# Feed-forward weight streaming: the second weight row is loaded in two halves with separate semaphores, and the GpSimd block-sum order is derived from estimated readiness

A Trainium2 kernel in raw Bass, reviewed for correctness before it was run.

## The reference

~~~python
import jax
import jax.numpy as jnp
from jax import lax
import numpy as np
D_MODEL = 1024
BATCH = 1
SEQ = 256
DEPTH = 1
DEC_BATCH = 1
DEC_SEQ = 512
PAST_LEN = 128
RET_HEADS = 8
RET_DK = 64
RET_DV = 64
RET_WIDTH = RET_HEADS * RET_DV
RET_CHUNK = 128
ROPE_BASE = 10000.0
HG_HEADS = 4
HG_DK = 128
HG_DV = 128
HG_KDIM = HG_HEADS * HG_DK
HG_WIDTH = HG_HEADS * HG_DV
HG_CHUNK = 64
HG_SUB = 8
D_FF = 2816
CONV_W = 3
EPS = 1e-6
IN_SPLITS = (RET_HEADS * RET_DK, RET_HEADS * RET_DK, RET_WIDTH, RET_WIDTH,
             HG_KDIM, HG_KDIM, HG_KDIM, HG_WIDTH, HG_WIDTH, D_MODEL, D_MODEL)
D_IN = 2 * RET_HEADS * RET_DK + 2 * RET_WIDTH + 3 * HG_KDIM + 2 * HG_WIDTH + 2 * D_MODEL
F32 = jnp.float32
kernel_name = "hybrid_retention_hgrn2_convffn_encoder"
def rmsnorm(x, w):
    xf = x.astype(F32)
    y = xf * lax.rsqrt(jnp.mean(xf * xf, axis=-1, keepdims=True) + EPS)
    return (y * w.astype(F32)).astype(x.dtype)
def head_rms(o):
    return o * lax.rsqrt(jnp.mean(o * o, axis=-1, keepdims=True) + EPS)
def split_heads(t, n_heads):
    b, l, _ = t.shape
    return t.reshape(b, l, n_heads, -1).transpose(0, 2, 1, 3).astype(F32)
def merge_heads(t):
    b, h, l, d = t.shape
    return t.transpose(0, 2, 1, 3).reshape(b, l, h * d)
def to_chunks(t, c):
    b, h, l, d = t.shape
    return t.reshape(b, h, l // c, c, d)
def flip_seq(t):
    return jnp.flip(t, axis=2)
def rotary(x):
    l, d = x.shape[-2], x.shape[-1]
    half = d // 2
    inv_freq = ROPE_BASE ** (-jnp.arange(half, dtype=F32) / half)
    ang = jnp.arange(l, dtype=F32)[:, None] * inv_freq[None, :]
    cos, sin = jnp.cos(ang), jnp.sin(ang)
    x1, x2 = x[..., :half], x[..., half:]
    return jnp.concatenate([x1 * cos - x2 * sin, x1 * sin + x2 * cos], axis=-1)
def chunk_state_scan(decay, ds):
    def step(s, inp):
        a, d = inp
        return a * s + d, s
    _, prev = lax.scan(step, jnp.zeros(ds.shape[1:], ds.dtype), (decay, ds))
    return prev
def retention_dir(q, k, v, log_gamma, inclusive):
    C = RET_CHUNK
    qc, kc, vc = to_chunks(q, C), to_chunks(k, C), to_chunks(v, C)
    idx = jnp.arange(C, dtype=F32)
    lg = log_gamma[:, None, None]
    diff = idx[:, None] - idx[None, :]
    mask = (diff >= 0) if inclusive else (diff > 0)
    dmat = jnp.where(mask, jnp.exp(jnp.where(mask, diff, 0.0) * lg), 0.0)
    scores = jnp.einsum('bhnid,bhnjd->bhnij', qc, kc) * dmat[None, :, None]
    o_intra = jnp.einsum('bhnij,bhnje->bhnie', scores, vc)
    k_w = kc * jnp.exp((C - 1.0 - idx)[:, None] * lg)[None, :, None]
    ds = jnp.einsum('bhncd,bhnce->bhnde', k_w, vc)
    ds_n = jnp.moveaxis(ds, 2, 0)
    decay = jnp.broadcast_to(jnp.exp(C * log_gamma)[None, None, :, None, None],
                             (ds_n.shape[0], 1, ds_n.shape[2], 1, 1))
    prev = jnp.moveaxis(chunk_state_scan(decay, ds_n), 0, 2)
    q_w = qc * jnp.exp((idx + 1.0)[:, None] * lg)[None, :, None]
    o_cross = jnp.einsum('bhncd,bhnde->bhnce', q_w, prev)
    return (o_intra + o_cross).reshape(v.shape)
def hgrn2_dir(q, k, v, g):
    C, c = HG_CHUNK, HG_SUB
    ns = C // c
    qc, kc, vc, gc = [to_chunks(t, C) for t in (q, k, v, g)]
    b = jnp.cumsum(gc, axis=-2)
    b_last = b[..., -1:, :]
    ds = jnp.einsum('bhncd,bhnce->bhnde', kc * jnp.exp(b_last - b), vc)
    decay = jnp.swapaxes(jnp.moveaxis(jnp.exp(b_last), 2, 0), -1, -2)
    prev = jnp.moveaxis(chunk_state_scan(decay, jnp.moveaxis(ds, 2, 0)), 0, 2)
    o_cross = jnp.einsum('bhncd,bhnde->bhnce', qc * jnp.exp(b), prev)
    sh = qc.shape[:3] + (ns, c, qc.shape[-1])
    qs, ks, bs = qc.reshape(sh), kc.reshape(sh), b.reshape(sh)
    vs = vc.reshape(qc.shape[:3] + (ns, c, vc.shape[-1]))
    b_start = jnp.concatenate([jnp.zeros_like(bs[..., :1, -1:, :]), bs[..., :-1, -1:, :]],
                              axis=-3)
    q_t = qs * jnp.exp(bs - b_start)
    before = jnp.arange(C)[None, :] < (jnp.arange(ns) * c)[:, None]
    rel = b_start - b[..., None, :, :]
    k_t = kc[..., None, :, :] * jnp.where(before[:, :, None], jnp.exp(jnp.minimum(rel, 0.0)), 0.0)
    a_inter = jnp.einsum('bhnaid,bhnajd->bhnaij', q_t, k_t)
    o_inter = jnp.einsum('bhnaij,bhnje->bhnaie', a_inter, vc)
    tri = jnp.arange(c)[:, None] >= jnp.arange(c)[None, :]
    rel_d = bs[..., :, None, :] - bs[..., None, :, :]
    dec = jnp.where(tri[..., None], jnp.exp(jnp.minimum(rel_d, 0.0)), 0.0)
    a_diag = jnp.einsum('bhnaid,bhnajd,bhnaijd->bhnaij', qs, ks, dec)
    o_diag = jnp.einsum('bhnaij,bhnaje->bhnaie', a_diag, vs)
    o_sub = (o_inter + o_diag).reshape(vc.shape)
    return (o_cross + o_sub).reshape(v.shape)
def token_mixer(hn, w_in, lb, w_ret_norm, w_hg_norm, w_ret_up, w_hg_up, w_out):
    dt = hn.dtype
    proj = hn @ w_in
    offsets = np.cumsum(IN_SPLITS)[:-1].tolist()
    rq, rk, rv, rg, hq, hf_fwd, hf_bwd, hi, hg, ga, gb = jnp.split(proj, offsets, axis=-1)
    q = rotary(split_heads(rq, RET_HEADS))
    k = rotary(split_heads(rk, RET_HEADS)) * RET_DK ** -0.5
    v = split_heads(rv, RET_HEADS)
    log_gamma = jnp.log(1.0 - 2.0 ** (-5.0 - jnp.arange(RET_HEADS, dtype=F32)))
    o_ret = (retention_dir(q, k, v, log_gamma, True)
             + flip_seq(retention_dir(flip_seq(q), flip_seq(k), flip_seq(v), log_gamma, False)))
    ret = merge_heads(head_rms(o_ret)) * w_ret_norm.astype(F32) * jax.nn.silu(rg.astype(F32))
    q2 = jax.nn.silu(split_heads(hq, HG_HEADS))
    i2 = split_heads(hi, HG_HEADS)
    def forget(pre, lower):
        f = lower + (1.0 - lower) * jax.nn.sigmoid(pre.astype(F32))
        return split_heads(1.0 - f, HG_HEADS), split_heads(jnp.log(f), HG_HEADS)
    k_f, g_f = forget(hf_fwd, lb[0])
    k_b, g_b = forget(hf_bwd, lb[1])
    o_hg = (hgrn2_dir(q2, k_f, i2, g_f)
            + flip_seq(hgrn2_dir(flip_seq(q2), flip_seq(k_b), flip_seq(i2), flip_seq(g_b))))
    hgo = merge_heads(head_rms(o_hg)) * w_hg_norm.astype(F32) * jax.nn.silu(hg.astype(F32))
    merged = (jax.nn.sigmoid(ga.astype(F32)) * (ret.astype(dt) @ w_ret_up).astype(F32)
              + jax.nn.sigmoid(gb.astype(F32)) * (hgo.astype(dt) @ w_hg_up).astype(F32))
    return merged.astype(dt) @ w_out
def conv_ffn(hn, w_ffn_in, conv_w, conv_b, w_ffn_down):
    dt = hn.dtype
    u, v = jnp.split(hn @ w_ffn_in, 2, axis=-1)
    pad = CONV_W // 2
    up = jnp.pad(u, ((0, 0), (pad, pad), (0, 0)))
    L = u.shape[1]
    uc = conv_b
    for t in range(CONV_W):
        uc = uc + up[:, t:t + L] * conv_w[t]
    return (jax.nn.gelu(uc) * v).astype(dt) @ w_ffn_down
def encode(x, w_in, lower_bounds, w_ret_norm, w_hg_norm, w_ret_up, w_hg_up, w_out,
           norm_mix, norm_ffn, w_ffn_in, conv_w, conv_b, w_ffn_down, norm_final):
    lbs = jnp.cumsum(jax.nn.softmax(lower_bounds.astype(F32), axis=0), axis=0)
    h = x
    for l in range(DEPTH):
        h = h + token_mixer(rmsnorm(h, norm_mix[l]), w_in[l], lbs[l], w_ret_norm[l],
                            w_hg_norm[l], w_ret_up[l], w_hg_up[l], w_out[l])
        h = h + conv_ffn(rmsnorm(h, norm_ffn[l]), w_ffn_in[l], conv_w[l], conv_b[l],
                         w_ffn_down[l])
    return rmsnorm(h, norm_final)
def setup_inputs(seed: int = 0) -> dict:
    key = jax.random.key(seed)
    ks = jax.random.split(key, 16)
    def dense(k, shape, fan_in):
        return jax.random.normal(k, shape, F32) * fan_in ** -0.5
    def gain(k, shape):
        return 1.0 + 0.02 * jax.random.normal(k, shape, F32)
    return {
        "x_prompt": jax.random.normal(ks[0], (BATCH, SEQ, D_MODEL), F32),
        "x_sample": jax.random.normal(ks[1], (DEC_BATCH, DEC_SEQ, D_MODEL), F32),
        "w_in": dense(ks[2], (DEPTH, D_MODEL, D_IN), D_MODEL),
        "lower_bounds": 0.1 * jax.random.normal(ks[3], (DEPTH + 1, 2, HG_KDIM), F32),
        "w_ret_norm": gain(ks[4], (DEPTH, RET_WIDTH)),
        "w_hg_norm": gain(ks[5], (DEPTH, HG_WIDTH)),
        "w_ret_up": dense(ks[6], (DEPTH, RET_WIDTH, D_MODEL), RET_WIDTH),
        "w_hg_up": dense(ks[7], (DEPTH, HG_WIDTH, D_MODEL), HG_WIDTH),
        "w_out": dense(ks[8], (DEPTH, D_MODEL, D_MODEL), D_MODEL),
        "norm_mix": gain(ks[9], (DEPTH, D_MODEL)),
        "norm_ffn": gain(ks[10], (DEPTH, D_MODEL)),
        "w_ffn_in": dense(ks[11], (DEPTH, D_MODEL, 2 * D_FF), D_MODEL),
        "conv_w": dense(ks[12], (DEPTH, CONV_W, D_FF), CONV_W),
        "conv_b": 0.01 * jax.random.normal(ks[13], (DEPTH, D_FF), F32),
        "w_ffn_down": dense(ks[14], (DEPTH, D_FF, D_MODEL), D_FF),
        "norm_final": gain(ks[15], (D_MODEL,)),
    }
def reference(x_prompt, x_sample, w_in, lower_bounds, w_ret_norm, w_hg_norm, w_ret_up,
              w_hg_up, w_out, norm_mix, norm_ffn, w_ffn_in, conv_w, conv_b, w_ffn_down,
              norm_final):
    y_prompt = encode(x_prompt, w_in, lower_bounds, w_ret_norm, w_hg_norm, w_ret_up, w_hg_up,
                      w_out, norm_mix, norm_ffn, w_ffn_in, conv_w, conv_b, w_ffn_down,
                      norm_final)
    y_sample = encode(x_sample, w_in, lower_bounds, w_ret_norm, w_hg_norm, w_ret_up, w_hg_up,
                      w_out, norm_mix, norm_ffn, w_ffn_in, conv_w, conv_b, w_ffn_down,
                      norm_final)
    return (y_prompt, y_sample)
_drawn_inputs = setup_inputs
def setup_inputs(seed=0):
    import zlib
    import numpy as np
    out = dict(_drawn_inputs(seed))
    spreads = {}
    factors = {'lower_bounds': 8.0,
     'w_ret_norm': 28.754,
     'w_hg_norm': 27.09,
     'norm_mix': 3.305,
     'norm_ffn': 14.338,
     'conv_b': 39.736,
     'norm_final': 8.191}
    for name, (base, spread) in spreads.items():
        noise = np.random.default_rng([zlib.crc32(name.encode()), seed]).standard_normal(out[name].shape)
        drawn = base * np.exp(spread * noise) if base else spread * noise
        out[name] = jnp.asarray(drawn.astype(out[name].dtype))
    for name, factor in factors.items():
        out[name] = (out[name] * factor).astype(out[name].dtype)
    return out
~~~

## The kernel before

This version passed the check below.

Parts that the change does not touch are left out, as marked.

~~~python
from contextlib import ExitStack
import numpy as np
import concourse.bass as bass
from concourse import mybir
ALU = mybir.AluOpType
ACT = mybir.ActivationFunctionType
F32 = mybir.dt.float32
F32R = mybir.dt.float32r
U32 = mybir.dt.uint32
P = 128
D = 1024
KD = D // P
NS, NP = 512, 256
T = NS + NP
NT = T // P
GROUPS = ((0, NS), (NS, NP))
HEADS_R, DK_R = 8, 64
PAIRS = HEADS_R // 2
HEADS_H = 4
FF = 2816
NF = FF // P
EPS = 1e-6
STRIP = NS + 3 * P
UNIT = 1024
HALF = T // 2
HK = KD // 2
PIECE = UNIT // 2
U_MIX = 8
U_HG = U_MIX * HEADS_H
U_UP = U_HG + HEADS_H
U_O0 = U_UP + 3 * KD
U_O1 = U_O0 + 4
U_D = U_O1 + 4
UNITS = U_D
NQ = NF // 2
STAGES = ((0, 5, (0, 1)), (5, 9, (2, 3)), (9, 13, (4, 5)), (13, 17, (6, 7)), (17, 22, (8, 9, 10)))
A11, A12, S2, S1, S3, A22, S4 = range(7)
def taken(lo, hi):
    out = []
    for i in range(lo, hi):
        behind = i > lo
        if i == 0:
            out += [(0, A11), (0, A12), (1, A11), (1, A12), (0, S1), (0, S2), (0, S3)]
            continue
        if i == 1:
            out += [(0, A22), (0, S4), (1, S2), (1, S1), (1, S3)]
            continue
        out += [(i, A11)] + [(i - 1, A22)] * behind + [(i, A12)] + [(i - 1, S4)] * behind + [(i, S2), (i, S1), (i, S3)]
    return out + [(hi - 1, A22), (hi - 1, S4)]
DOWN = [(A11, A12, S2, S1, S3, S4, A22)] * 4 + [(A11, A12, S2, S1, S4, S3, A22)]
DEST = {A11: (0, 0), A12: (0, 0), S2: (0, 1), S1: (1, 1), S3: (1, 1), S4: (0, 1), A22: (1, 0)}
ON_A = (A11, S2, S3, A22)
def down_pair(q):
    return NF + q
ORD, PLACE, FREED, PIECES, SEQ, SUMMED = {}, {}, {}, {}, [], []
for _p in range(2 * U_D):
    FREED[_p] = (False, _p // 2 + 1)
_p = 2 * U_D
for _d, (_lo, _hi, _qs) in enumerate(STAGES):
    for _f in taken(_lo, _hi) + [(down_pair(_q), _x) for _x in DOWN[_d] for _q in _qs]:
        ORD[_f], PLACE[_f], PIECES[_p], FREED[_p] = len(ORD), _p, _f, (True, len(ORD) + 1)
        _p += 1
PLACES = _p
BASE = 2 * U_D
for _lo, _hi, _qs in STAGES:
    SEQ += list(range(_lo, _hi)) + [down_pair(_q) for _q in _qs]
    SUMMED += [(_i, _x) for _i in range(_lo, _hi) for _x in (S3, S2, S1, A22)]
    SUMMED += [(down_pair(_q), _x) for _xs in ((S3, S2), (S1,), (A22,)) for _q in _qs for _x in _xs]
LAST_Q = NQ - 1
def raw_of(j):
    return 2 if j == down_pair(LAST_Q) else SEQ.index(j) % 2
def loads_of(j):
    return sum(raw_of(i) == raw_of(j) for i in SEQ[:SEQ.index(j) + 1])
def sums_of(j):
    return sum(i > 0 and raw_of(i) == raw_of(j) for i in SEQ[:SEQ.index(j) + 1])
def prior_of(j):
    here = [i for i in SEQ[:SEQ.index(j)] if raw_of(i) == raw_of(j)]
    return here[-1] if here else None
GATES = (A11, A12, A22, S3, S2, S1, S4)
def gate_form(q, x):
    return 7 * q + GATES.index(x) + 1
AF = NT * D + 7 * 2 * 2 * HALF + 2 * UNIT + 2 * PIECE + 2 * T + T + T + HALF + T + T
REGION = 4 * (AF + 14 * HK * HALF)
TILES2 = (0, 3, 1, 2, 4, 5)
HY = {0: 0, 3: 1, 1: 2, 2: 3, 4: 0, 5: 4}
PLAIN = -1
FORMS = [(0, PLAIN), (1, A22), (1, S1), (1, S3), (1, S2), (1, S4), (2, PLAIN), (3, PLAIN),
         (4, S1), (5, S1), (4, S2), (5, S2), (4, S3), (5, S3), (4, A22), (5, A22), (4, S4), (5, S4)]
FORMS_AT = {1: FORMS[0:1], 2: FORMS[1:4], 3: FORMS[4:7], 4: FORMS[7:8]}
SUMS = (S1, S3, S2, S4)
GATE_SUMS = (S3, S1, S2, S4)
FIRST_SUMS = (S1, S2, S3, A22)
V_MIX, V_FFN, V_GATE, V_CONV, V_LB = 0, 8, 16, 24, 24 + 4 * NF
V_N = V_LB + 16
LEVELS = [1 << i for i in range(9)]
JOBS = ["hoT", "roT", "diag", 1, 2, 4, "hgT", 8, 16, 32, 64, 128, 256, "hgPV", "rvT"]
MERGED = ["roT", "diag", 1, 2, 4, 8, 16, 32, 64]
MOVED = ["hoT", "hgT", 128, 256, "hgPV", "rvT"]
GATED = [0, 1, 2, 4, 5, 6, 3, 7]
def strided(ap, offset, dims):
    return bass.AP(tensor=ap.tensor, offset=ap.offset + offset, ap=[list(ap.ap[0])] + dims)
def facing(ap, s, t0, n):
    return strided(ap, t0, [[2 * s, n // (2 * s)], [T + s, 2], [1, s]])
def jobs_done(hd, job):
# ... lines 105 to 109 left out
def after(eng, sem, value):
    if not isinstance(value, int) or value > 0:
        eng.wait_ge(sem, value)
def at(i):
    return bass.ds(i, 1)
def build(nc, x_s, x_p, units, pairs, vec, w_final, ident_d, masks_d, rot_d, strips_d, y_s, y_p):
    with ExitStack() as ctx:
        def sem(name):
            return ctx.enter_context(nc.semaphore(name))
        def persistent(name, shape, dtype=F32):
            return ctx.enter_context(nc.sbuf_tensor(name, shape, dtype))
        def region(*tensors):
            with ExitStack() as phase:
                return [phase.enter_context(nc.sbuf_tensor(n, s, d)) for n, s, d in tensors]
        raw = persistent("raw", [P, 2, UNIT])
        ring = persistent("ring", [P, 8, 2, PIECE], F32R)
        ident = persistent("ident", [P, P])
        vecs = persistent("vecs", [P, V_N])
# ... lines 128 to 151 left out
        _, gf, raw2, tb, u2, v2, cb, mid, ge, gs, af = region(
            ("b0", [P, NT, D], F32), ("gf", [P, 7, 2, 2, HALF], F32R), ("raw2", [P, 2, UNIT], F32), ("tb", [P, 2, PIECE], F32),
            ("u2", [P, 2, T], F32), ("v2", [P, T], F32), ("cb", [P, T], F32), ("mid", [P, HALF], F32),
            ("ge", [P, T], F32), ("gs", [P, 2, HALF], F32), ("af", [P, 7, 2, HK, HALF], F32R))
        _, raw3, tb3, _, gf3, wfin, junk2, hw = region(
            ("c0", [P, AF], F32), ("raw3", [P, 2, UNIT], F32), ("tb3", [P, PIECE], F32), ("c1", [P, PIECE], F32),
            ("gf3", [P, 7, 2, 1, HALF], F32R),
            ("wfin", [P, D], F32), ("junk2", [P, PIECE], F32), ("hw", [P, NT, D], F32))
        _, sums0 = region(("e0", [P, AF], F32), ("sums0", [P, 7, 2, HK, HALF], F32))
        _, stat = region(("f0", [P, REGION // 4], F32), ("stat", [P, 6, NT], F32))
        ps = ctx.enter_context(nc.psum_tensor("ps", [P, 8, 512], F32))
# ... lines 163 to 165 left out
        vec_ld, mix_ld, strip_ld, fin_ld, out_st = sem("vec_loaded"), sem("mix_loaded"), sem("strip_loaded"), sem("fin_loaded"), sem("out_stored")
        h_ld = sem("h_loaded")
        hi_split, lo_split, unit_done = sem("hi_split"), sem("lo_split"), sem("unit_done")
        dfree = [sem("dense0_free"), sem("dense1_free")]
        sq_done, var_done, sd_done, xn_done, tr_done, y_done, yhi_done, ylo_done = (
            sem(n) for n in ("sq_done", "var_done", "sd_done", "xn_done", "tr_done", "y_done", "yhi_done", "ylo_done"))
        seeded = sem("root_seeded")
        lb_max, lb_exp = sem("lb_max"), sem("lb_exp")
        sg, sc = sem("sigmoid_done"), sem("sigmoid_used")
        vt_done, swap_done, rot_done = sem("vT_done"), sem("swap_done"), sem("rotary_done")
        kq_hi, kq_lo = sem("ret_hi"), sem("ret_lo")
        rs, rp, rpv, ro = sem("ret_scores"), sem("ret_decayed"), sem("ret_pv"), sem("ret_out")
        qk_done, q_up, k_up, yc_done = sem("qk_done"), sem("q_updated"), sem("k_updated"), sem("yc_done")
        mj, mg, mv = sem("mixer_job"), sem("mixer_merged"), sem("mixer_moved")
        sqh, veps, sdh, normed, ghi, glo = (
            sem(n) for n in ("head_sq", "head_var", "head_sd", "head_normed", "gated_hi", "gated_lo"))
        upf, m32, mhi, mlo = sem("up_free"), sem("merged32"), sem("merged_hi"), sem("merged_lo")
        w_done, h_up = sem("wout_done"), sem("h_updated")
        c_done, conv_done, gelu_done, g32_done, g_hi, g_lo = (
            sem(n) for n in ("centre_done", "conv_done", "gelu_done", "g32_done", "g_hi", "g_lo"))
        pu_ld = [sem(f"pair_u_loaded{b}") for b in range(3)]
        pv_ld = [sem(f"pair_v_loaded{b}") for b in range(3)]
        fhi, flo, fdone, first_sum = sem("piece_hi"), sem("piece_lo"), sem("product_done"), sem("first_weights_combined")
        sec_ld = [sem(f"second_loaded{b}") for b in range(3)]
        t_sum = {x: [sem(f"weights{x}_summed{b}") for b in range(3)] for x in (S1, S2, S3, A22)}
        s_done, s_last, fyhi, fylo = sem("tokens_combined"), sem("last_tokens_combined"), sem("forms_hi"), sem("forms_lo")
        p1_cp, p12_cp, p13_cp = sem("first_copied"), sem("second_copied"), sem("third_copied")
        c11_dn, c22_dn, c12_dn = sem("c11_done"), sem("c22_done"), sem("c12_done")
        dn, out_rdy, out_rdy0 = sem("down_done"), sem("out_ready"), sem("out_first_half_ready")
        gs_done = sem("gates_combined")
        half_sq, half_var, root_done, weighed = sem("half_squares"), sem("half_variance"), sem("root_inverted"), sem("out_weighed")
        raws, seconds = (raw, raw2, raw3), (tb[:, 0, :], tb[:, 1, :], tb3[:])
        def source(i, x):
            r = raws[raw_of(i)]
            if i == 0 and x in FIRST:
                return FIRST[x]
            return {A11: r[:, 0, 0:PIECE], A12: r[:, 0, PIECE:UNIT], S4: r[:, 1, PIECE:UNIT], S3: r[:, 1, 0:PIECE],
                    S1: r[:, 0, 0:PIECE], S2: seconds[raw_of(i)], A22: seconds[raw_of(i)]}[x]
        FIRST = {S1: sums0[:, A22, 0, :, 2 * P:3 * P], S2: sums0[:, S4, 1, :, 2 * P:3 * P], A22: sums0[:, S4, 0, :, 2 * P:3 * P]}
        def place_of(i, x, a):
            place = ring[:, PLACE[i, x] % 8, a, :]
            return place.rearrange("p (a n) -> p a n", a=HK) if i == 0 and x in FIRST else place
        def await_place(eng, p):
            product, count = FREED[p - 8]
            eng.wait_ge(fdone if product else unit_done, count)
        def pieces(t):
            return t.rearrange("p (a n) -> p a n", a=2)
        BANK_A, BANK_C = (0, 6), 7
        def sum_weights(pool, j, x):
            b = raw_of(j)
            r, second = raws[b], seconds[b]
            u, v = pairs[j, 0], pairs[j, 1]
            if x == S3:
                pool.wait_ge(pv_ld[b], 16 * loads_of(j))
                out, block = r[:, 1, 0:PIECE], v[:, PIECE:UNIT]
            elif x == S2:
                pool.wait_ge(sec_ld[b], 16 * sums_of(j))
                pool.wait_ge(t_sum[S3][b], 16 * sums_of(j))
                out, block = second, r[:, 1, 0:PIECE]
            elif x == S1:
                pool.wait_ge(pu_ld[b], 16 * loads_of(j))
                pool.wait_ge(flo, ORD[j, A11] + 1)
                out, block = r[:, 0, 0:PIECE], v[:, 0:PIECE]
            else:
                pool.wait_ge(flo, ORD[j, S2] + 1)
                out, block = second, u[:, PIECE:UNIT]
            pool.dma_start(out, block, accum_op=ALU.add).then_inc(t_sum[x][b], 16)
        def gate_place(q, x, b):
            return gf3[:, x, b, 0, :] if q == LAST_Q else gf[:, x, b, q % 2, :]
        GATE = {A11: ge[:, 0:HALF], A12: cb[:, 0:HALF], A22: cb[:, HALF:T], S3: gs[:, 0, :], S2: gs[:, 1, :],
                S1: ge[:, HALF:T], S4: ge[:, 0:HALF]}
        def down_bank(hi, x, t):
            return 2 + t if x in ON_A else (5, BANK_A[hi % 2], 1)[t]
        def down_base(d):
            return 2 * NT + 21 * d
        def early(t):
            return slice(0, PIECE) if t < 3 else slice(PIECE, D)
        def late(t):
            return slice(PIECE, D) if t < 3 else slice(0, PIECE)
        def bank_e(i):
            return 2 if i == 1 else 1
# ... lines 247 to 256 left out
        def form_place(o, x, b):
            t = TILES2[o]
            cols = slice((t % 3) * P, (t % 3 + 1) * P)
            return af[:, A11:A12 + 1, b, :, cols] if x == PLAIN else af[:, x, b, :, cols]
        def combine_tokens(eng, c, x, done, base):
            a11, a12, a21, a22, second = token_blocks(c)
# ... lines 263 to 276 left out
        def _(sp):
            def load(n, parity):
                after(sp, lo_split, n - 1)
                src = units[n] if isinstance(n, int) else units[at(n), :, :].rearrange("a p n -> (a p) n")
                sp.dma_start(raw[:, parity, :], src).then_inc(raw_ld[parity], 16)
            xs = x_s.rearrange("(t p) d -> t p d", p=P)
            xp = x_p.rearrange("(t p) d -> t p d", p=P)
            for t in range(NT):
                sp.dma_start(x_in[:, t, :], xs[t] if t < 4 else xp[t - 4]).then_inc(x_ld[t], 16)
            def mixer_loads(hd):
                for u in range(U_MIX):
                    load(hd * U_MIX + u, u % 2)
                    if u == 5:
                        after(sp, rp, 12 * hd)
                        src = strips_d[hd] if isinstance(hd, int) else strips_d[at(hd), :, :].rearrange("a p n -> (a p) n")
                        sp.dma_start(strips[:].rearrange("p a n -> p (a n)"), src).then_inc(strip_ld, 16)
            mixer_loads(0)
            with sp.Fori(1, HEADS_H) as hd:
                mixer_loads(hd)
            with sp.Fori(U_HG // 2, (U_O0 + 4) // 2) as i:
                load(2 * i, 0)
                load(2 * i + 1, 1)
            sp.wait_ge(unit_done, U_O0)
            sp.dma_start(h[:, 0:4, :], x_s.rearrange("(t p) d -> p t d", p=P)).then_inc(h_ld, 16)
            sp.dma_start(h[:, 4:6, :], x_p.rearrange("(t p) d -> p t d", p=P)).then_inc(h_ld, 16)
            with sp.Fori((U_O0 + 4) // 2, U_D // 2) as i:
                load(2 * i, 0)
                load(2 * i + 1, 1)
            for j in SEQ:
                b, prior = raw_of(j), prior_of(j)
                if j == 0:
                    sp.wait_ge(lo_split, U_D)
                elif j == 1:
                    sp.wait_ge(w_done, 2 * NT)
                elif prior is None:
                    sp.wait_ge(fdone, ORD[NF - 1, A11] + 1)
                else:
                    sp.wait_ge(flo, max(ORD[prior, A12], ORD[prior, S1]) + 1)
                sp.dma_start(raws[b][:, 0, :], pairs[j, 0]).then_inc(pu_ld[b], 16)
                if j > 0:
                    if prior is not None:
                        sp.wait_ge(flo, ORD[prior, A22] + 1)
                    sp.dma_start(seconds[b], pairs[j, 0][:, 0:PIECE]).then_inc(sec_ld[b], 16)
                if prior is not None:
                    sp.wait_ge(flo, max(ORD[prior, S3], ORD[prior, S4]) + 1)
                sp.dma_start(raws[b][:, 1, :], pairs[j, 1]).then_inc(pv_ld[b], 16)
            sp.wait_ge(fdone, ORD[NF - 1, S4] + 1)
            sp.dma_start(wfin[:], w_final).then_inc(fin_ld, 16)
            ys = y_s.rearrange("(t p) d -> t p d", p=P)
            yp = y_p.rearrange("(t p) d -> t p d", p=P)
            for t in range(NT):
                sp.wait_ge(out_rdy0, t + 1)
                sp.wait_ge(out_rdy, t + 1)
                sp.dma_start(ys[t] if t < 4 else yp[t - 4], hw[:, t, :]).then_inc(out_st, 16)
            sp.wait_ge(out_st, 16 * NT)
        @blk.scalar
        def _(act):
            act.dma_start(vecs[:], vec).then_inc(vec_ld, 16)
            act.dma_start(ident[:], ident_d).then_inc(vec_ld, 16)
            def split_hi(n, slot):
                after(act, raw_ld[slot % 2], 8 * (n - slot % 2) + 16)
                after(act, unit_done, n - 3)
                act.activation(ring[:, 2 * slot:2 * slot + 2, 0, :], pieces(raw[:, slot % 2, :]), ACT.Copy).then_inc(hi_split, 1)
            def square(src, t, base, out):
                act.drain()
                act.activation(out, src, ACT.Square, accum_out=stat[:, 0, t:t + 1]).then_inc(sq_done, 1)
            def sqrt(t, base):
                act.wait_ge(var_done, base + t + 1)
                act.activation(stat[:, 2, t:t + 1], stat[:, 1, t:t + 1], ACT.Sqrt).then_inc(sd_done, 1)
            def norm_hi(t, base, y):
# ... lines 347 to 397 left out
            def move(hd, job):
# ... lines 399 to 406 left out
                elif job == "hoT":
                    tile = hd + HEADS_H - 1
                    dst, src, w = (oT[:, tile, :], src[:, 0:T], vecs[:, V_GATE + tile:V_GATE + tile + 1]) if isinstance(hd, int) else (
                        oT[:, at(tile), :], src[:, None, 0:T], vecs[:, bass.ds(V_GATE + tile, 1)])
                    act.activation(dst, src, ACT.Copy, scale=w).then_inc(mv, 1)
                elif job == 128:
# ... lines 413 to 438 left out
            def mixer(hd, first):
                n = U_MIX * hd
                if not first:
                    sigmoid(n - 1, 4 * hd, 7)
                split_hi(n + 2, 2)
# ... lines 444 to 448 left out
                split_hi(n + 4, 0)
                if not first:
                    ret_out(hd - 1)
                    head_sqrt(hd - 1)
                sigmoid(n + 2, 4 * hd + 3, 2)
                split_hi(n + 5, 1)
                if not first:
                    move(hd, "hoT")
                copy_y(hd, 1)
# ... lines 458 to 499 left out
            with act.Fori(0, 2) as i2:
                for jj in range(4):
# ... lines 502 to 510 left out
                    act.wait_ge(m32, j + 1)
                    act.activation(merged[:, 0, at(j), :], tg[:, None, 0, :], ACT.Copy).then_inc(mhi, 1)
            for n in range(U_O0, U_O1):
                split_hi(n + 2, (n + 2) % 4)
            split_hi(U_O1 + 2, 2)
            split_hi(U_O1 + 3, 3)
            def hi_piece(i, x):
                if x in (A11, A12):
                    act.wait_ge(pu_ld[raw_of(i)], 16 * loads_of(i))
                elif x == S4:
                    act.wait_ge(pv_ld[raw_of(i)], 16 * loads_of(i))
                elif i == 0:
                    act.wait_ge(first_sum, FIRST_SUMS.index(x) + 1)
                else:
                    act.wait_ge(t_sum[x][raw_of(i)], 16 * sums_of(i))
                p = PLACE[i, x]
                await_place(act, p)
                act.activation(place_of(i, x, 0), source(i, x), ACT.Copy).then_inc(fhi, 1)
            hi_next = [BASE]
            def hi_upto(p):
                for q in range(hi_next[0], min(p, PLACES - 1) + 1):
                    hi_piece(*PIECES[q])
                    hi_next[0] = q + 1
            def hi_form(o, x):
# ... lines 535 to 553 left out
            def first_copy(i):
                act.wait_ge(fdone, ORD[i, A11] + 1)
                if i >= 2:
                    act.wait_ge(conv_done, i - 1)
                act.activation(u2[:, i % 2, 0:HALF], ps[:, BANK_A[i % 2], 0:HALF], ACT.Copy).then_inc(p1_cp, 1)
            def second_copy(i):
                act.wait_ge(fdone, ORD[i, S2] + 1)
                if i >= 1:
                    act.wait_ge(c12_dn, i)
                act.activation(mid[:], ps[:, BANK_A[i % 2], 0:HALF], ACT.Copy).then_inc(p12_cp, 1)
            def third_copy(i):
                act.wait_ge(fdone, ORD[i, S3] + 1)
                if i >= 1:
                    act.wait_ge(g32_done, i)
                act.activation(v2[:, HALF:T], ps[:, BANK_A[i % 2], 0:HALF], ACT.Copy).then_inc(p13_cp, 1)
            def centre(i):
                act.wait_ge(fdone, ORD[i, A22] + 1)
                act.wait_ge(c11_dn, i + 1)
                if i % 2 == 1:
# ... lines 573 to 583 left out
            def gate_hi(i):
                q = i // 2
                act.wait_ge(g32_done, i + 1)
                for x in GATES[:1] if i % 2 == 0 else GATES[1:]:
                    if x in GATE_SUMS:
                        act.wait_ge(gs_done, 4 * q + GATE_SUMS.index(x) + 1)
                    if q == LAST_Q:
                        act.wait_ge(fdone, ORD[NF - 1, S4] + 1)
                    elif q >= 2:
                        act.wait_ge(fdone, ORD[down_pair(q - 2), x] + 1)
                    act.activation(gate_place(q, x, 0), GATE[x], ACT.Copy).then_inc(g_hi, 1)
            def squares(t, half, out):
# ... lines 596 to 609 left out
            hi_form(4, A22)
            act.wait_ge(flo, ORD[0, S1] + 1)
            hi_form(5, A22)
            hi_upto(BASE + 7)
            hi_form(4, S4)
            act.wait_ge(flo, ORD[0, A22] + 1)
            hi_form(5, S4)
            hi_upto(BASE + 8)
            third_copy(0)
            first_copy(1)
            for d, (lo, hi, qs) in enumerate(STAGES):
# ... lines 621 to 648 left out
                for n, x in enumerate(DOWN[d]):
# ... lines 650 to 654 left out
                    if hi == NF and n == 2:
                        act.wait_ge(fdone, ORD[NF - 1, S4] + 1)
                        for t in range(3):
                            act.wait_ge(h_up, down_base(d) + 3 + t + 1)
# ... lines 659 to 681 left out
        def _(dve):
# ... lines 683 to 690 left out
            def scale(src, t, base, out):
# ... lines 692 to 694 left out
                if t >= 2:
                    dve.wait_ge(tr_done, base + t - 1)
                dve.tensor_scalar(out[:, t % 2, :], src, stat[:, 3, t:t + 1], None, ALU.mult).then_inc(xn_done, 1)
            def weigh(t, base, col, bank, y):
                dve.wait_ge(tr_done, base + t + 1)
                y = y[:, t % 2, :].rearrange("p (k n) -> p k n", k=KD)
                dve.tensor_tensor(y,
                                  ps[:, bank:bank + 2, :].rearrange("p b (k n) -> p (b k) n", n=P),
                                  vecs[:, col:col + KD, None].broadcast_to([P, KD, P]), ALU.mult).then_inc(y_done, 1)
            def norm_low(t, base, y):
                dve.wait_ge(yhi_done, base + t + 1)
# ... lines 706 to 967 left out
            def lo_piece(i, x):
                dve.wait_ge(fhi, ORD[i, x] + 1)
                dve.tensor_tensor(place_of(i, x, 1), source(i, x), place_of(i, x, 0).bitcast(F32), ALU.subtract).then_inc(flo, 1)
            lo_next = [BASE]
            def lo_upto(p):
                for q in range(lo_next[0], min(p, PLACES - 1) + 1):
                    lo_piece(*PIECES[q])
                    lo_next[0] = q + 1
            def weigh2(o):
                dve.wait_ge(tr_done, NT + o + 1)
                dve.tensor_tensor(hy[:, HY[TILES2[o]]], ps[:, 4:6, :].rearrange("p b (k n) -> p (b k) n", n=P),
                                  vecs[:, V_FFN:V_FFN + KD, None].broadcast_to([P, KD, P]), ALU.mult).then_inc(y_done, 1)
                dve.drain()
            def lo_form(o, x):
# ... lines 982 to 984 left out
            for o in range(NT):
# ... lines 986 to 993 left out
                dve.drain()
                dve.tensor_scalar(hxn[:, o % 2, :], h[:, TILES2[o], :], stat[:, 3, o:o + 1], None, ALU.mult).then_inc(xn_done, 1)
                for form in FORMS_AT.get(o, ()):
                    lo_form(*form)
# ... lines 998 to 1000 left out
            def join_first(i):
                dve.wait_ge(fdone, ORD[i, A12] + 1)
                dve.wait_ge(p1_cp, i + 1)
                u = u2[:, i % 2, 0:HALF]
                dve.tensor_tensor(u, ps[:, bank_e(i), 0:HALF], u, ALU.add).then_inc(c11_dn, 1)
            def join_last(i):
                dve.wait_ge(fdone, ORD[i, S4] + 1)
                dve.wait_ge(p12_cp, i + 1)
                dve.tensor_tensor(v2[:, 0:HALF], ps[:, BANK_C, 0:HALF], mid[:], ALU.subtract).then_inc(c12_dn, 1)
            def join_third(i):
                dve.wait_ge(fdone, ORD[i, S3] + 1)
                dve.wait_ge(p13_cp, i + 1)
                dve.tensor_tensor(v2[:, HALF:T], ps[:, BANK_C, 0:HALF], v2[:, HALF:T], ALU.subtract).then_inc(c22_dn, 1)
            def conv(i):
                dve.wait_ge(c_done, i + 1)
                for tap, to, frm in ((0, 1, 0), (2, 0, 1)):
                    for c0, w in GROUPS:
                        cs = cb[:, c0 + to:c0 + to + w - 1]
                        ins = dve.scalar_tensor_tensor(
                            out=cs, in0=u2[:, i % 2, c0 + frm:c0 + frm + w - 1],
                            scalar=vecs[:, V_CONV + tap * NF + i:V_CONV + tap * NF + i + 1], in1=cs,
                            op0=ALU.mult, op1=ALU.add)
                    if tap == 0:
# ... lines 1024 to 1036 left out
            def gate_sums(i):
# ... lines 1038 to 1044 left out
                dve.wait_ge(gs_done, 4 * q + 3)
                dve.wait_ge(g_lo, gate_form(q, A11))
                dve.tensor_tensor(GATE[S4], GATE[A12], GATE[S2], ALU.add).then_inc(gs_done, 1)
            def gate_lo(i, forms=None):
                q = i // 2
                for x in forms or (GATES[:1] if i % 2 == 0 else GATES[1:]):
                    dve.wait_ge(g_hi, gate_form(q, x))
                    dve.tensor_tensor(gate_place(q, x, 1), GATE[x], gate_place(q, x, 0).bitcast(F32), ALU.subtract).then_inc(g_lo, 1)
            def down_sums(d, hi, qs, x, tiles):
# ... lines 1054 to 1056 left out
                for t in tiles:
                    if t == 2 and not last:
                        dve.wait_ge(fdone, ORD[down_pair(qs[-1]), x] + 1)
                    else:
                        dve.wait_ge(dn, 14 * d + 2 * DOWN[d].index(x) + t + 1)
# ... lines 1062 to 1085 left out
            lo_form(4, S4)
            dve.wait_ge(flo, ORD[0, S2] + 1)
            lo_form(5, S4)
            join_third(0)
            join_first(0)
            for d, (lo, hi, qs) in enumerate(STAGES):
                for i in range(lo, hi):
                    lo_upto(PLACE[i, A11] + 5)
                    if i > lo:
                        lo_upto(PLACE[i - 1, A22] + 5)
                    lo_upto(PLACE[i, A12] + 5)
                    if i > 0:
                        join_first(i)
                    if i > lo:
                        lo_upto(PLACE[i - 1, S4] + 5)
                        join_last(i - 1)
                        conv(i - 1)
                    lo_upto(PLACE[i, S2] + 5)
                    lo_upto(PLACE[i, S1] + 5)
                    if i > lo:
                        gate(i - 1)
                    lo_upto(PLACE[i, S3] + 5)
                    if i > 0:
                        join_third(i)
                    if i > lo and i % 2 == 0:
                        gate_sums(i - 1)
                    if i > lo and i < NF - 1:
                        gate_lo(i - 1)
                lo_upto(PLACE[hi - 1, A22] + 5)
                lo_upto(PLACE[hi - 1, S4] + 5)
                join_last(hi - 1)
                if hi == NF:
                    gate_lo(NF - 2)
                    conv(hi - 1)
                    gate(NF - 1)
                    gate_lo(NF - 1, GATES[1:3])
                    gate_sums(NF - 1)
                    gate_lo(NF - 1, GATES[3:])
                for n, x in enumerate(DOWN[d]):
                    if hi < NF or n < 6:
                        lo_upto(PLACE[down_pair(qs[-1]), x] + 5)
                    if hi < NF:
                        down_sums(d, hi, qs, x, range(3))
                        if n == 0:
# ... lines 1130 to 1144 left out
                    elif x == S4:
# ... lines 1146 to 1155 left out
                        for t in range(3):
                            dve.tensor_scalar(hw[:, t, late(t)], hw[:, t, late(t)], stat[:, 3, t:t + 1], None, ALU.mult).then_inc(out_rdy, 1)
                    elif x == S3:
                        dve.drain()
                        for t in range(3, NT):
                            dve.tensor_tensor(hw[:, t, early(t)], h[:, t, early(t)], wfin[:, early(t)], ALU.mult).then_inc(weighed, 1)
                        dve.wait_ge(half_sq, NT)
                        dve.tensor_scalar(stat[:, 5, 3:NT], stat[:, 4, 3:NT], 1.0 / D, EPS, ALU.mult, ALU.add).then_inc(half_var, 1)
            for t in range(3, NT):
                down_sums(d, hi, qs, A22, (t - 3,))
                dve.drain()
                dve.tensor_tensor(hw[:, t, late(t)], h[:, t, late(t)], wfin[:, late(t)], ALU.mult).then_inc(weighed, 1)
                dve.wait_ge(sq_done, 2 * NT + t + 1)
                dve.wait_ge(half_var, 2)
                dve.tensor_scalar(stat[:, 1, t:t + 1], stat[:, 0, t:t + 1], 1.0 / D, stat[:, 5, t:t + 1], ALU.mult,
                                  ALU.add).then_inc(var_done, 1)
                dve.wait_ge(sd_done, 2 * NT + 1 + t - 3 + 1)
                dve.reciprocal(stat[:, 3, t:t + 1], stat[:, 2, t:t + 1]).then_inc(root_done, 1)
                dve.wait_ge(root_done, 1 + t - 3 + 1)
                dve.tensor_scalar(hw[:, t, late(t)], hw[:, t, late(t)], stat[:, 3, t:t + 1], None, ALU.mult).then_inc(out_rdy, 1)
        @blk.gpsimd
        def _(pool):
            def blocks(t):
                return t.rearrange("p (a n) -> p a n", a=HK)
            r = raws[raw_of(0)]
            b11, b21, b12, b22 = (blocks(r[:, a, b * PIECE:b * PIECE + PIECE]) for a in range(2) for b in range(2))
            pool.wait_ge(mlo, KD)
            pool.wait_ge(pu_ld[raw_of(0)], 16)
            pool.wait_ge(pv_ld[raw_of(0)], 16)
            pool.tensor_tensor(FIRST[S1], b12, b11, ALU.add).then_inc(first_sum, 1)
            pool.wait_ge(first_sum, 1)
            pool.tensor_tensor(FIRST[S2], b22, FIRST[S1], ALU.add).then_inc(first_sum, 1)
            pool.tensor_tensor(b12, b22, b12, ALU.add).then_inc(first_sum, 1)
            pool.wait_ge(first_sum, 2)
            pool.tensor_tensor(FIRST[A22], b21, FIRST[S2], ALU.add).then_inc(first_sum, 1)
            pool.wait_ge(y_done, NT + 2)
            for x in SUMS:
                combine_tokens(pool, 0, x, s_done, 0)
            for j, x in SUMMED[4:]:
                sum_weights(pool, j, x)
        @blk.tensor
        def _(pe):
            def transposes(src, bank, t, base):
                pe.wait_ge(xn_done, base + t + 1)
                for k in range(KD):
                    ins = pe.transpose(ps[:, bank + k // 4, (k % 4) * P:(k % 4 + 1) * P],
                                       src[:, t % 2, k * P:(k + 1) * P], ident[:])
                ins.then_inc(tr_done, 1)
            pe.wait_ge(vec_ld, 32)
            def first_transposes(t):
                if t >= 2:
                    pe.wait_ge(y_done, t - 1)
                transposes(xn, 4 + 2 * (t % 2), t, 0)
            for t in range(4):
                first_transposes(t)
            def passes(out, piece, w0, w1, m, mt, cols, start, stop, stationary_w=True):
                for i, (a, b) in enumerate(((0, 0), (0, 1), (1, 0))):
                    w = ring[:, piece, a, w0:w1]
                    x = m[:, b, mt, cols[0]:cols[1]]
                    ins = pe.matmul(out, w if stationary_w else x, x if stationary_w else w,
                                    start=start and i == 0, stop=stop and i == 2)
                return ins
            def part(n, slot, bank, i):
# ... lines 1219 to 1256 left out
            def job(hd, what, first=False):
# ... lines 1258 to 1267 left out
                else:
                    pe.wait_ge(mv, moved_to(hd, JOBS[j - 2]))
                out = lambda c0, w: psf[:, b * 512 + c0:b * 512 + c0 + w]
                tok = lambda c: (c * P, (c + 1) * P)
                if what == "diag":
                    pe.wait_ge(qk_done, hd + 1)
# ... lines 1274 to 1311 left out
            WHEN = {(3, 5): "diag", (4, 1): 1, (4, 3): 2, (4, 5): 4, (5, 0): "hgT", (5, 2): 8,
                    (5, 4): 16, (6, 0): 32, (6, 2): 64, (6, 5): 128, (7, 1): 256, (7, 3): "hgPV", (7, 5): "rvT"}
            def mixer_part(hd, first, u, i):
                k = 6 * u + i
                if not first and k == 1:
                    retention_start(hd - 1)
                if not first and 2 <= k < 14:
                    retention_part(hd - 1, k - 2)
                if not first and (u, i) == (3, 2):
                    job(hd, "hoT")
                    job(hd, "roT")
# ... lines 1323 to 1375 left out
            def rows(n, k2, m, mt, t, bank, start, stop):
                return passes(ps[:, bank, :], 2 * n % 8 + k2, 0, PIECE, m, mt, (t * P, (t + 1) * P), start, stop, stationary_w=False)
            pe.wait_ge(dfree[0], 26)
            pe.wait_ge(dfree[1], 26)
# ... lines 1380 to 1415 left out
            def product(i, x, bank, first):
                p = PLACE[i, x] % 8
                pe.wait_ge(flo, ORD[i, x] + 1)
                for k in range(HK):
                    for j, (a, b) in enumerate(((0, 0), (0, 1), (1, 0))):
# ... lines 1421 to 1475 left out
            def down(hi, qs, d):
                order, base, q0, q1 = DOWN[d], down_base(d), qs[0], qs[-1]
                for n, x in enumerate(order):
                    last = d == len(STAGES) - 1 and n == 6
                    steps = [(q, t) for t in range(3) for q in qs] if last else [(q, t) for q in qs for t in range(3)]
                    for q, t in steps:
                        if t == 0:
                            pe.wait_ge(flo, ORD[down_pair(q), x] + 1)
                            pe.wait_ge(g_lo, gate_form(q, x))
                        if q == q0:
# ... lines 1486 to 1542 left out
def kernel(**inputs):
# ... lines 1544 to 1560 left out
    args = [nc.dram_tensor(k, v.shape, mybir.dt.from_np(v.dtype), kind="ExternalInput").ap() for k, v in arrays.items()]
    outs = [nc.dram_tensor(k, [n, D], F32, kind="ExternalOutput").ap() for k, n in (("y_s", NS), ("y_p", NP))]
# ... lines 1563 to 1566 left out
~~~

## The change

Each weight pair's second row used to arrive in one DMA that waited until the previous tenant's S3, S4 and A22 pieces were all consumed. The row is now loaded as two halves. The B12 half can start once the previous S3 piece is split, and it signals `pw_ld`, so the S3 sum no longer waits for the S4 half. The accumulating DMAs on GpSimd are sorted by `ready`, an estimate of when each wait is met, so an early-ready sum is not queued behind a late one.

~~~diff
--- before.py
+++ after.py
@@ -51,9 +51,9 @@
 DEST = {A11: (0, 0), A12: (0, 0), S2: (0, 1), S1: (1, 1), S3: (1, 1), S4: (0, 1), A22: (1, 0)}
 ON_A = (A11, S2, S3, A22)
 def down_pair(q):
     return NF + q
-ORD, PLACE, FREED, PIECES, SEQ, SUMMED = {}, {}, {}, {}, [], []
+ORD, PLACE, FREED, PIECES, SEQ = {}, {}, {}, {}, []
 for _p in range(2 * U_D):
     FREED[_p] = (False, _p // 2 + 1)
 _p = 2 * U_D
 for _d, (_lo, _hi, _qs) in enumerate(STAGES):
@@ -63,10 +63,8 @@
 PLACES = _p
 BASE = 2 * U_D
 for _lo, _hi, _qs in STAGES:
     SEQ += list(range(_lo, _hi)) + [down_pair(_q) for _q in _qs]
-    SUMMED += [(_i, _x) for _i in range(_lo, _hi) for _x in (S3, S2, S1, A22)]
-    SUMMED += [(down_pair(_q), _x) for _xs in ((S3, S2), (S1,), (A22,)) for _q in _qs for _x in _xs]
 LAST_Q = NQ - 1
 def raw_of(j):
     return 2 if j == down_pair(LAST_Q) else SEQ.index(j) % 2
 def loads_of(j):
@@ -76,8 +74,19 @@
 def prior_of(j):
     here = [i for i in SEQ[:SEQ.index(j)] if raw_of(i) == raw_of(j)]
     return here[-1] if here else None
 GATES = (A11, A12, A22, S3, S2, S1, S4)
+def ready(j, x):
+    prior = prior_of(j)
+    if x == A22:
+        return ORD[j, S2] - 5
+    if x == S1:
+        return ORD[j, A11] - 5
+    two = (ORD[prior, S3] - 3 if prior is not None else ORD[NF - 1, A11] + 2 if j > 1 else 0)
+    if x == S3:
+        return two
+    return min(max(two + 2.5, ORD[j, A11] - 6), ORD[j, S2] - 5.5)
+SUMMED = sorted(((_j, _x) for _j in SEQ[1:] for _x in (S3, S2, S1, A22)), key=lambda f: ready(*f))
 def gate_form(q, x):
     return 7 * q + GATES.index(x) + 1
 AF = NT * D + 7 * 2 * 2 * HALF + 2 * UNIT + 2 * PIECE + 2 * T + T + T + HALF + T + T
 REGION = 4 * (AF + 14 * HK * HALF)
@@ -186,8 +195,9 @@
         pu_ld = [sem(f"pair_u_loaded{b}") for b in range(3)]
         pv_ld = [sem(f"pair_v_loaded{b}") for b in range(3)]
         fhi, flo, fdone, first_sum = sem("piece_hi"), sem("piece_lo"), sem("product_done"), sem("first_weights_combined")
         sec_ld = [sem(f"second_loaded{b}") for b in range(3)]
+        pw_ld = [sem(f"pair_b12_loaded{b}") for b in range(3)]
         t_sum = {x: [sem(f"weights{x}_summed{b}") for b in range(3)] for x in (S1, S2, S3, A22)}
         s_done, s_last, fyhi, fylo = sem("tokens_combined"), sem("last_tokens_combined"), sem("forms_hi"), sem("forms_lo")
         p1_cp, p12_cp, p13_cp = sem("first_copied"), sem("second_copied"), sem("third_copied")
         c11_dn, c22_dn, c12_dn = sem("c11_done"), sem("c22_done"), sem("c12_done")
@@ -215,9 +225,9 @@
             b = raw_of(j)
             r, second = raws[b], seconds[b]
             u, v = pairs[j, 0], pairs[j, 1]
             if x == S3:
-                pool.wait_ge(pv_ld[b], 16 * loads_of(j))
+                pool.wait_ge(pw_ld[b], 16 * loads_of(j))
                 out, block = r[:, 1, 0:PIECE], v[:, PIECE:UNIT]
             elif x == S2:
                 pool.wait_ge(sec_ld[b], 16 * sums_of(j))
                 pool.wait_ge(t_sum[S3][b], 16 * sums_of(j))
@@ -312,15 +322,18 @@
                     sp.wait_ge(fdone, ORD[NF - 1, A11] + 1)
                 else:
                     sp.wait_ge(flo, max(ORD[prior, A12], ORD[prior, S1]) + 1)
                 sp.dma_start(raws[b][:, 0, :], pairs[j, 0]).then_inc(pu_ld[b], 16)
+                if prior is not None:
+                    sp.wait_ge(flo, ORD[prior, S3] + 1)
+                sp.dma_start(raws[b][:, 1, 0:PIECE], pairs[j, 1][:, 0:PIECE]).then_inc(pw_ld[b], 16)
                 if j > 0:
                     if prior is not None:
                         sp.wait_ge(flo, ORD[prior, A22] + 1)
                     sp.dma_start(seconds[b], pairs[j, 0][:, 0:PIECE]).then_inc(sec_ld[b], 16)
                 if prior is not None:
-                    sp.wait_ge(flo, max(ORD[prior, S3], ORD[prior, S4]) + 1)
-                sp.dma_start(raws[b][:, 1, :], pairs[j, 1]).then_inc(pv_ld[b], 16)
+                    sp.wait_ge(flo, ORD[prior, S4] + 1)
+                sp.dma_start(raws[b][:, 1, PIECE:UNIT], pairs[j, 1][:, PIECE:UNIT]).then_inc(pv_ld[b], 16)
             sp.wait_ge(fdone, ORD[NF - 1, S4] + 1)
             sp.dma_start(wfin[:], w_final).then_inc(fin_ld, 16)
             ys = y_s.rearrange("(t p) d -> t p d", p=P)
             yp = y_p.rearrange("(t p) d -> t p d", p=P)
@@ -1180,8 +1193,9 @@
             r = raws[raw_of(0)]
             b11, b21, b12, b22 = (blocks(r[:, a, b * PIECE:b * PIECE + PIECE]) for a in range(2) for b in range(2))
             pool.wait_ge(mlo, KD)
             pool.wait_ge(pu_ld[raw_of(0)], 16)
+            pool.wait_ge(pw_ld[raw_of(0)], 16)
             pool.wait_ge(pv_ld[raw_of(0)], 16)
             pool.tensor_tensor(FIRST[S1], b12, b11, ALU.add).then_inc(first_sum, 1)
             pool.wait_ge(first_sum, 1)
             pool.tensor_tensor(FIRST[S2], b22, FIRST[S1], ALU.add).then_inc(first_sum, 1)
@@ -1190,9 +1204,9 @@
             pool.tensor_tensor(FIRST[A22], b21, FIRST[S2], ALU.add).then_inc(first_sum, 1)
             pool.wait_ge(y_done, NT + 2)
             for x in SUMS:
                 combine_tokens(pool, 0, x, s_done, 0)
-            for j, x in SUMMED[4:]:
+            for j, x in SUMMED:
                 sum_weights(pool, j, x)
         @blk.tensor
         def _(pe):
             def transposes(src, bank, t, base):
~~~

## The check

The check is the build for the chip, then a run in the instruction-level simulator with its race detector on. The run must end, and the outputs must be finite and agree with the reference within bounds. The ways it can end:

A. it passes
B. a data race: two accesses to the same memory (SBUF, PSUM or DRAM) that nothing orders, a PSUM bank conflict among them
C. a semaphore race: a wait that different increments can meet, or an increment or clear that is not ordered with a wait and can change what the wait sees
D. deadlock or hang: instructions wait on each other for ever, whether the build finds the cycle, the simulator stops, or the run times out
E. NaN or inf turns up in an output or on the way
F. wrong values: finite, but they differ from the reference by more than the check allows
G. a read of memory that was never written or still holds another tile's data, or an access out of bounds
H. the build refuses the kernel: no space, an operand or instruction that the hardware rules do not allow, or a check of the builder such as low-precision accumulation
I. the chip stops the program with an error

## The review, before the run

**Buffer `raws[b][:, 1, 0:PIECE]`.** Its readers are the S3 accumulate, which adds onto it, the S3 hi/lo pieces, the S2 accumulate, which uses it as a source, and GpSimd for pair 0.
- The load now waits only for `flo >= ORD[prior, S3] + 1`; the old order also passed the A22 wait first. The risk is S2's DMA read of the previous tenant.
- S2 precedes S3 in `taken` and in both `DOWN` orders, and `flo` advances in piece order.
- So that wait implies S2's hi piece ran, which waited on `t_sum[S2]`. The read has finished.
- For prior 0, `hi_piece` waits `first_sum >= 3` for S3, which covers `FIRST[S1]` and the in-place `b12` sum.

**Buffer `raws[b][:, 1, PIECE:UNIT]`.** Only S4 reads it, plus GpSimd for pair 0. The load waits on S4. For pair 0, S3 is piece 6 and S4 is piece 8, so the `b22` reads are finished. The S3 accumulate takes its block from DRAM, so dropping its `pv_ld` wait is sound. The halves are disjoint bytes.

**First loads.** Pairs 0, 1 and `down_pair(10)` skip the prior wait. They stand behind the same `lo_split`, `w_done` and `fdone` waits as before. `raw3`, `tb3` and `c1` total 3072 floats, exactly `af[:, A11]`, so the A11 `fdone` wait covers the added half load too.

**Semaphores.** Every pair increments `pw_ld[b]` once by 16, matching `16 * loads_of(j)`. The next load on that buffer follows S3's `flo`, which follows GpSimd's wait on the current one, so increments do not mix. `pv_ld` is closed the same way through ACT's S4 wait. The Trainium skill's DMA page warns about two in-flight DMAs sharing a semaphore; that does not occur here. GpSimd also waits on `pw_ld` before reading pair 0's `b12`.

**SP order.** S3 precedes A22 in every sequence, so the new wait before the `seconds` load adds no later dependency.

**GpSimd order, the least trusted place.** GpSimd is in-order, so no item may wait for a `flo` that needs a sum queued behind it. Working `ready` out:
- Start: S1(1) at -3, S3(1) 0, S2(1) 2.5, S3(2) 3, A22(1) 4, S2(2) 6, S1(2) 7, S3(3) 8. S1(1) needs piece 2, while the first piece needing a listed sum is 9. S1(2) needs piece 12, and sums 9 to 11 are ahead of it.
- First down group: S2(d0) 29, S3(d1) 29, S1(d0) 30, S1(d1) 31, S2(d1) 31.5, A22(d0) 34, A22(d1) 35. S1(d1) needs piece 36, and the first sum still queued is piece 40.
- Next stage: S3(5) 40, S3(6) 41, S2(5) 43, S1(5) 44, A22(5) 46. S3(6) overtakes S2(5). SP must first pass `seconds` for pair 5, which needs A22(d0), piece 47, whose sum is at 34. S2(5) itself is piece 51.
- Steady state: A22(6) at 53 needs piece 58, with S2(6) at 48 and A22(5) at 46 ahead of it.
- Last stage: S3(d10) at 203 precedes S2(d8) and S3(d9) at 204. SP reaches d10 only after d9's S4(21) wait, piece 209. All sums through A22(21), piece 208 and key 200, are ahead; the next one queued is piece 216.

The later stages repeat with period 42. Within each pair S3 precedes S2 and S2 precedes A22. Within each buffer the pairs stay in order, so `t_sum` counts keep their meaning. The list holds 32 × 4 = 128 items, as `SUMMED[4:]` did.

**Lookahead.** ACT's hi schedule is partly unseen. The narrowest gap between a required piece and a pending sum is 3, at S1(5) (49 against 52), and the old order had that gap too. The newly created gaps are 4 or more.

**Rest.** Sum formulas, shapes and dtypes are unchanged. `ready` handles prior 0 with `is not None`. Three extra semaphores leave room. PSUM is untouched.

A 90%, B 3%, C 1%, D 4%, E 0%, F 1%, G 0.5%, H 0.5%, I 0%.

Forecast: A.

## The result

The version passed the check. It also gave the right result on a Trainium2 chip.

## An earlier try

An earlier version of this change deadlocked:

~~~text
DeadlockException: Deadlock detected!
simulate(): machine quiescent with 33 timeline(s) still parked — deadlock:
  core 0 I-1250: parked on SemWait { wait: SyncWait { sync_type: semaphore, id: 186, ant_name: Some("weights2_summed1"), wait_mode: sem_ge_imm, wait_value: Some(16), wait_reg: None }, receive_overhead_ns: 4 }
  core 0 I-225: parked on SemWait { wait: SyncWait { sync_type: semaphore, id: 173, ant_name: Some("piece_lo"), wait_mode: sem_ge_imm, wait_value: Some(11), wait_reg: None }, receive_overhead_ns: 0 }
  core 0 I-3496: parked on SemWait { wait: SyncWait { sync_type: semaphore, id: 172, ant_name: Some("piece_hi"), wait_mode: sem_ge_imm, wait_value: Some(10), wait_reg: None }, receive_overhead_ns: 7 }
  core 0 I-3498: parked on DeviceAcquire { device: Engine { engine: DVE, component: WAIT_STAGE }, role: OTHER, parts: DeviceParts { mask: 65535, mode: 0 } }
  core 0 I-3500: parked on DeviceAcquire { device: Engine { engine: DVE, component: WAIT_STAGE }, role: OTHER, parts: DeviceParts { mask: 65535, mode: 0 } }
  core 0 I-3502: parked on DeviceAcquire { device: Engine { engine: DVE, component: WAIT_STAGE }, role: OTHER, parts: DeviceParts { mask: 65535, mode: 0 } }
[cut]
~~~

From that version to this one:

~~~diff
--- before.py
+++ after.py
@@ -71,26 +71,26 @@
     return sum(raw_of(i) == raw_of(j) for i in SEQ[:SEQ.index(j) + 1])
 def sums_of(j):
     return sum(i > 0 and raw_of(i) == raw_of(j) for i in SEQ[:SEQ.index(j) + 1])
 def prior_of(j):
     here = [i for i in SEQ[:SEQ.index(j)] if raw_of(i) == raw_of(j)]
     return here[-1] if here else None
 GATES = (A11, A12, A22, S3, S2, S1, S4)
 def ready(j, x):
     prior = prior_of(j)
+    if x == A22:
+        return ORD[j, S2] - 5
     if x == S1:
         return ORD[j, A11] - 5
-    if x == A22:
-        return ORD[j, S2] - 5
-    three = (ORD[prior, S3] - 5 if prior is not None else ORD[NF - 1, A11] if j > 1 else 0) + 2
+    two = (ORD[prior, S3] - 3 if prior is not None else ORD[NF - 1, A11] + 2 if j > 1 else 0)
     if x == S3:
-        return three
-    return max(three + 2.5, ORD[j, A11] - 6)
+        return two
+    return min(max(two + 2.5, ORD[j, A11] - 6), ORD[j, S2] - 5.5)
 SUMMED = sorted(((_j, _x) for _j in SEQ[1:] for _x in (S3, S2, S1, A22)), key=lambda f: ready(*f))
 def gate_form(q, x):
     return 7 * q + GATES.index(x) + 1
 AF = NT * D + 7 * 2 * 2 * HALF + 2 * UNIT + 2 * PIECE + 2 * T + T + T + HALF + T + T
 REGION = 4 * (AF + 14 * HK * HALF)
 TILES2 = (0, 3, 1, 2, 4, 5)
 HY = {0: 0, 3: 1, 1: 2, 2: 3, 4: 0, 5: 4}
 PLAIN = -1
 FORMS = [(0, PLAIN), (1, A22), (1, S1), (1, S3), (1, S2), (1, S4), (2, PLAIN), (3, PLAIN),
~~~

## Which parts matter

Each of these was run through the same check:

- the change without its part at lines 219 to 316 (from `pool.wait_ge(pv_ld[b], 16 * loads_of(j))`) of the kernel before: deadlocked ("DeadlockException: Deadlock detected! / simulate(): machine quiescent with 8 timeline(s) still parked — deadlock: /   core 0 I-1089: parked on SemWait { wait: SyncWait { sync_type: semaphore, id: 194, ant_name: Some("tokens_combined"), wait_mode: sem_ge_imm, wait_value: Some(1), wait_reg: None }, receive_overhead_ns: 8 }")
- the change without its part at lines 321 to 322 (from `sp.wait_ge(flo, max(ORD[prior, S3], ORD[prior, S4]) + 1)`) of the kernel before: failed with a data race ("RaceCondition: Single-core race (core 0) / WRITE(raw) without proper synchronization with prior op WRITE(raw) that updates pair_b12_loaded0 to 16, but this WRITE only waited on pair_b12_loaded0 >= 0. Both are SDMA packets (numbered per (queue, engine) ring, over the whole run, in the order their producers registered them): prior is packets on HWDGE queue of SP (qSPDynamicHW) engines 0,1,2,3,4,5,6,7,8,9,10,11,12,13,14,15 (#81 on engine 0); current is packets on HWDGE queue of SP (qSPDynamicHW) engines 0,1,2,3,4,5,6,7,8,9,10,11,12,13,14,15 (#82 on engine 0")

## Why

**GpSimd order: S2 before A22.** GpSimd issues its accumulating DMAs in list order. The A22 item of a pair waits on `pool.wait_ge(flo, ORD[j, S2] + 1)`. The S2 piece cannot be split until the S2 item has signalled `t_sum[S2]`, so S2 must stand ahead of A22 in `SUMMED`.

For pair 1, `ORD[1, A11]` is 2 and `ORD[1, S2]` is 9. The keys are now S1 -3, S3 0, S2 2.5 and A22 4.

The earlier try had S3 at 2, S2 at max(4.5, -4) = 4.5 and A22 at 4. In code order A22(1) therefore stood in front of S2(1), and the ring was:
- GpSimd, at A22(1), needs `flo >= 10`.
- DVE, at piece 9, needs `piece_hi` 10, as printed.
- ACT, at piece 9, needs `weights2_summed1` 16, as printed. S2 is number 2 and pair 1 uses buffer 1.
- The increment it needs belongs to S2(1), which is queued behind A22(1).

The parked wait on `piece_lo` 11 fits SP waiting to load pair 3 (`max(3, 10) + 1`). It hangs on the ring and is not part of it. GpSimd's own line is not in the printed part of the message.

Two edits undid this. The start value for pair 1 fell by 2, and the cap `ORD[j, S2] - 5.5` keeps S2 at least half a step before A22 for every pair. By count either edit alone puts S2(1) before A22(1): 2.5 or 3.5 against 4. Neither was run alone. Over the 32 pairs the cap never binds with the present stages, so it guards against a later change of the plan.

**GpSimd order: S3 before S2.** S2 also waits on `t_sum[S3]`. The cap could have pushed S2 ahead of S3 if `two` exceeded `ORD[j, S2] - 5.5`. It does not: 0 against 3.5 for pair 1, and 203 against 212.5 for the last down pair.

**The two halves of the row.** `raws[b][:, 1, 0:PIECE]` and `raws[b][:, 1, PIECE:UNIT]` are disjoint, so two loads issued by SP without a wait on the first one's semaphore touch no common byte. With the old full-row load left after the new half load, the run failed with a race. The second WRITE of `raw` "only waited on pair_b12_loaded0 >= 0" against a prior WRITE that raises it to 16. Both sat on SP's queue, which did not order them.

**The `pw_ld` count.** Each pair adds 16 once, and S3 waits for `16 * loads_of(j)`. With the B12 load and S3's new wait left out, nothing increments `pw_ld`. GpSimd's start, `pool.wait_ge(pw_ld[raw_of(0)], 16)`, then cannot be met. `combine_tokens`, which signals `s_done`, comes after it in GpSimd's code, and the printed line is a wait for `tokens_combined` 1. That run deadlocked.

**Reuse of the B12 half.** The load waits for `flo >= ORD[prior, S3] + 1`. Every order puts S2 before S3, so the S2 accumulate that reads this half has finished by then. A wait on an earlier piece would have left the S3 split's own reads of this half uncovered (not run).

**Not settled.** The sorted order was not run without the load split, nor the split without the sort. The start-up `pw_ld` wait was not left out alone. How far ACT runs ahead lies partly in lines not printed. No timing is shown, so any gain is open.

## On a chip

This version also gave the right result on a Trainium2 chip, so for the inputs run there nothing stayed open as to values. The simulator's race check matters because a missed order may show on a chip only at some timings: the Trainium skill's page on DMA says that two DMAs on the same engine and queue are not ordered and that only the full completion increment shows the data has landed. One right run does not prove every timing, and no run shown measures speed.

## The review in hindsight

The forecast was right. The deciding step was to compute the `ready` keys with numbers and check that "Within each pair S3 precedes S2 and S2 precedes A22", and that no item waits for a piece that needs a sum queued behind it. That is the rule the earlier try broke.

It also rightly named the GpSimd order as the least trusted place, and "The halves are disjoint bytes" is the point on which the run with the full-row load raced.

The margin it gave, S1(5) at 49 against 52, is a gap in pieces and was counted rightly. It gave no margin in keys, though the place that had failed was pair 1, where S2 and A22 are 1.5 key steps apart. It did not explain the cap `ORD[j, S2] - 5.5`, the term that makes S2 before A22 hold for any pair, and it stated S3 before S2 without showing that the cap could not reverse them.

## What to carry to other kernels

When the issue order of an in-order engine comes from a sorted estimate, compute the keys of the first items and of those with no predecessor, where the formula takes its special branch. The keys must keep every true dependency: in the earlier try a difference of 0.5 between two keys of pair 1 was a deadlock. When one load is split in two, check that the ranges are disjoint and that every wait on the new semaphore has an increment, since a leftover full-row load raced and a missing half load deadlocked.
